# A change to a kernel

A Trainium2 kernel in Tile. Each change is traced through the code before it is run; then its result is given, and at the end why.

## The inputs

From the reference program:

~~~python
D_MODEL = 1024
BATCH = 1
SEQ = 1024
DEPTH = 1
SSM_HEADDIM = 64
SSM_HEADS = 16
SSM_INNER = SSM_HEADS * SSM_HEADDIM
SSM_GROUPS = 2
SSM_HPG = SSM_HEADS // SSM_GROUPS
SSM_STATE = 64
CONV_K = 4
CHUNK = 128
CONV_DIM = SSM_INNER + 2 * SSM_GROUPS * SSM_STATE
ATT_HEADS = 8
ATT_HEADDIM = 128
ATT_INNER = ATT_HEADS * ATT_HEADDIM
Q_BLOCK = 128
N_BRANCHES = 2
EPS = 1e-6
IN_SPLITS = (SSM_INNER, CONV_DIM, SSM_HEADS, ATT_INNER, ATT_INNER, ATT_INNER, ATT_INNER, ATT_HEADS, N_BRANCHES * D_MODEL)
IN_COLS = int(sum(IN_SPLITS))
CHUNK_2 = 64
D_MIX = D_MODEL
HEAD_DIM = 64
ATT_WIDTH = 3 * D_MIX // 8
ATT_HEADS_2 = ATT_WIDTH // HEAD_DIM
ATT_PAST_CHUNKS = 8
ATT_BAND = (ATT_PAST_CHUNKS + 1) * CHUNK_2
REL_CLIP = 128
ML_WIDTH = 3 * D_MIX // 8
ML_HEADS = ML_WIDTH // HEAD_DIM
CONV_WIDTH = 4
GLA_WIDTH = D_MIX - ATT_WIDTH - ML_WIDTH
GLA_HEADS = 4
GLA_DV = GLA_WIDTH // GLA_HEADS
GLA_DK = GLA_DV // 2
GLA_KW = GLA_HEADS * GLA_DK
GLA_RANK = 16
GLA_TAU = 16.0
def setup_inputs(seed=0):
    out = dict(first_inputs(seed))
    for name, value in second_inputs(seed + 1).items():
        if name != "x":
            out[name + "_2"] = value
    return out
def setup_inputs(seed=0):
    import zlib
    import numpy as np
    out = dict(_drawn_inputs(seed))
    spreads = {}
    factors = {'b_ada': 6.868,
     'norm_w': 3.819,
     'conv_b': 8.0,
     'd_skip': 129.427,
     'ssm_norm_w': 5.922,
     'b_gate': 21.34,
     'b_alpha_2': 4.986,
     'rel_bias_2': 8.0,
     'ml_norm_g_2': 3.247}
    for name, (base, spread) in spreads.items():
        noise = np.random.default_rng([zlib.crc32(name.encode()), seed]).standard_normal(out[name].shape)
        drawn = base * np.exp(spread * noise) if base else spread * noise
        out[name] = __import__('jax').numpy.asarray(drawn.astype(out[name].dtype))
    for name, factor in factors.items():
        out[name] = (out[name] * factor).astype(out[name].dtype)
    return out
~~~

## The kernel

This version passes the check below. Parts that the changes do not touch are left out, as marked.

~~~python
from contextlib import ExitStack
import concourse.bass as bass
import concourse.tile as tile
from concourse import mybir
from concourse.masks import make_identity
from concourse._compat import with_exitstack
F32 = mybir.dt.float32
F32R = mybir.dt.float32r
I32 = mybir.dt.int32
RSQ, RSA, RSF = 0x5F1FFFF9 - 2 ** 31, 2.38924456, 0.703952253
RSC = 3.0 / 8 * RSF ** 5
AF = mybir.ActivationFunctionType
ALU = mybir.AluOpType
# ... lines 14 to 21 stand in the diff
BP = 2
# ... lines 23 to 30 stand in the diff
T = 1024
D = 1024
KT = D // P
NT = T // P
EPS = 1e-6
NEG = -1e30
def chain(*gens):
    for g in gens:
        yield from g
def blend(ch, fill, rho):
    tc = tf = 0.0
    ch, fill = iter(ch), iter(fill)
    live = [True, True]
    while any(live):
        i = 1 if live[1] and (not live[0] or tf < tc * rho) else 0
        try:
            d = next((ch, fill)[i]) or 0.0
        except StopIteration:
            live[i] = False
            continue
        if i:
            tf += d
        else:
            tc += d
        yield d
def run_all(g):
    for _ in g:
        pass
# ... lines 59 to 65 left out
):
    nc = tc.nc
    V, A, G, PE, SP = nc.vector, nc.scalar, nc.gpsimd, nc.tensor, nc.sync
    cst = ctx.enter_context(tc.tile_pool(name="cst", bufs=1))
# ... lines 70 to 79 left out
        return dr.tile(list(shape), F32, name=name)
    def acc():
        return ps_a.tile([P, 512], F32, tag="acc", name="acc")
    def psb():
        return ps_b.tile([P, 512], F32, tag="psb", name="psb")
    idf = cst.tile([P, P], F32, name="idf")
# ... lines 86 to 92 left out
    G.affine_select(out=tri_u, in_=ones, pattern=[[1, P]], compare_op=ALU.is_ge, fill=0.0,
                    base=0, channel_multiplier=-1)
    G.affine_select(out=sel, in_=ones, pattern=[[0, P]], compare_op=ALU.is_ge, fill=0.0,
                    base=-(P - 1), channel_multiplier=1)
# ... lines 97 to 106 left out
    at = {}
    o = 0
    for nm, ap in names:
        at[nm] = (o, ap.shape[0])
        o += ap.shape[0]
    def load_cols(pool, dst, parts):
        n = sum(ap.shape[0] for ap in parts)
        rows = pool.tile([n, P], F32, tag="rows", name="rows", bufs=2)
# ... lines 115 to 119 left out
        pt = psb()
        PE.transpose(pt[:, :n], rows, idf[:n, :n])
        V.tensor_copy(out=dst, in_=pt[:, :n])
# ... lines 123 to 143 left out
        A.activation(out=aexp, in_=aexp, func=AF.Exp)
# ... lines 145 to 151 left out
        (lo_eng or V).tensor_tensor(out=lo, in0=src, in1=tsum(hi), op=ALU.subtract)
    def rsqrt(dst, src, scale):
        V.tensor_scalar(out=dst, in0=src, scalar1=scale, scalar2=EPS, op0=ALU.mult, op1=ALU.add)
        G.tensor_tensor(out=dst, in0=dst, in1=mhalf[:, :src.shape[-1]], op=ALU.pow)
    def w_view(W):
        return W.rearrange("(k p) n -> p k n", p=P)
    def wload(W, segs):
        n = sum(s[1] for s in segs)
        res = []
# ... lines 161 to 205 left out
    with tc.tile_pool(name="p0", bufs=1) as p0:
# ... lines 207 to 211 left out
        def x_tile(t):
            xt = stg[1][:, t, :]
            SP.dma_start(out=xt, in_=x[0, t * P:t * P + P, :])
            sq = p0.tile([P, D], F32, tag="sq", name="sq", bufs=1)
# ... lines 216 to 282 left out
        V.tensor_scalar(out=ch, in0=col("c"), scalar1=0.5, scalar2=None, op0=ALU.mult)
        A.activation(out=cs_, in_=ch, func=AF.Tanh)
        V.scalar_tensor_tensor(out=cs_, in0=cs_, scalar=1.0, in1=ch, op0=ALU.add, op1=ALU.mult)
# ... lines 286 to 329 left out
    with tc.tile_pool(name="sc1", bufs=1) as sc:
# ... lines 331 to 341 left out
        V.tensor_scalar(out=cwh, in0=cols1[:, at["conv_b"][0]:at["conv_b"][0] + 50], scalar1=0.5, scalar2=None,
                        op0=ALU.mult)
# ... lines 344 to 354 left out
        def conv_tile(w, ci, tile_i, dst):
# ... lines 356 to 360 left out
            A.activation(out=dst, in_=raw[:, 4:], func=AF.Identity, scale=cwh[:, 10 + 30 + tile_i:10 + 31 + tile_i],
                         bias=cwh[:, tile_i:tile_i + 1])
# ... lines 363 to 456 left out
            S = sc.tile([P, 256], F32, tag="S", name="S", bufs=2)
# ... lines 458 to 464 left out
            def turn(cc):
                pts[cc] = psb()
                for i in range(2):
                    PE.transpose(pts[cc][:, i * P:i * P + P], xs[2 * j + i][:, cc * P:cc * P + P], idf)
# ... lines 469 to 471 left out
                L = sc.tile([P, 4, P], F32, tag="L", name="L", bufs=3)
# ... lines 473 to 585 left out
        pt = psb()
# ... lines 587 to 590 left out
        pt = psb()
        PE.transpose(pt[0:NT, :P], r8, idf)
        r8T = sc.tile([NT, P], F32, name="r8T")
        V.tensor_copy(out=r8T, in_=pt[0:NT, :P])
# ... lines 595 to 603 left out
    V.tensor_scalar(out=bgh, in0=col("b_gate"), scalar1=0.5, scalar2=None, op0=ALU.mult)
# ... lines 605 to 618 left out
    with tc.tile_pool(name="sc2", bufs=1, reuse_waits="tile") as sc:
# ... lines 620 to 647 left out
            vh = sc.tile([P, NT, P], F32R, tag="vh", name="vh", bufs=2)
            vl = sc.tile([P, NT, P], F32R, tag="vl", name="vl", bufs=2)
# ... lines 650 to 655 left out
        def fox_chain(h):
# ... lines 657 to 666 left out
                W = sc.tile([P, T], F32, tag="W", name="W", bufs=3)
# ... lines 668 to 671 left out
                mx = sc.tile([P, 4], F32, tag="mx", name="mx", bufs=4)
# ... lines 673 to 691 left out
            def value(jq):
                op_ = psb()
                oo = op_[:, :256]
                nk = 2 * jq + 2
                pp = {}
                def turn(kp):
                    last = kp == nk // 2 - 1
                    pt = psb()
                    for u in range(2):
                        kb = 2 * kp + u
                        for i in range(2):
                            if last and u == 1 and i == 0:
                                continue
                            PE.transpose(pt[:, u * 256 + i * P:u * 256 + i * P + P],
                                         rows[2 * jq + i][:, kb * P:kb * P + P], idf)
                    ph = sc.tile([P, 512], F32R, tag="ph", name="ph", bufs=2)
                    pl = sc.tile([P, 512], F32R, tag="pl", name="pl", bufs=2)
                    if last:
                        for r in (slice(0, 256), slice(384, 512)):
                            split(pt[:, r], ph[:, r], pl[:, r])
                    else:
                        split(pt, ph, pl)
                    pp[kp] = ph, pl
                def product(kp):
                    last = kp == nk // 2 - 1
                    ph, pl = pp[kp]
                    for u in range(2):
                        kb = 2 * kp + u
                        lo_ = P if (last and u == 1) else 0
                        r = slice(u * 256 + lo_, u * 256 + 256)
                        od = oo[:, lo_:]
                        PE.matmul(od, lhsT=vh[:, kb, :], rhs=ph[:, r], start=kb == 0, stop=False)
                        PE.matmul(od, lhsT=vh[:, kb, :], rhs=pl[:, r], start=False, stop=False)
                        PE.matmul(od, lhsT=vl[:, kb, :], rhs=ph[:, r], start=False, stop=kb == nk - 1)
                for kp in range(nk // 2 + 1):
                    if kp < nk // 2:
                        turn(kp)
                        yield 0.43
                    if kp:
                        product(kp - 1)
                        yield 0.64
                at_ = sc.tile([P, 256], F32, tag="at", name="at", bufs=2)
                SP.dma_start(out=at_, in_=za_d[h * P:h * P + P, jq * 256:jq * 256 + 256])
                V.scalar_tensor_tensor(out=at_, in0=at_, scalar=0.5, in1=oo, op0=ALU.mult, op1=ALU.mult)
                SP.dma_start(out=att_d[h * P:h * P + P, jq * 256:jq * 256 + 256], in_=at_)
            rows = {}
# ... lines 738 to 760 left out
    with tc.tile_pool(name="bp", bufs=1, reuse_waits="tile") as bp:
# ... lines 762 to 796 left out
        with tc.tile_pool(name="sc4", bufs=1, reuse_waits="tile") as sc:
# ... lines 798 to 800 left out
            def bcast(r):
                pr = psb()
# ... lines 803 to 807 left out
            def out_half(half):
# ... lines 809 to 812 left out
                for j in range(4):
                    w = wload(w_out, [(256 * j, 256)])
                    for i in range(2):
# ... lines 816 to 831 left out
                        else:
                            for s_, e_, sc_ in ((s1, V, 1.0), (s2, G, fw)):
                                sq = sc.tile([P, 512], F32, tag="sq", name="sq", bufs=3)
# ... lines 835 to 843 left out
                w_ = sc.tile([P, 4], F32, tag="w_", name="w_", bufs=2)
# ... lines 845 to 850 left out
                pr = bcast(v[:, 4:8])
# ... lines 852 to 857 left out
                pr = bcast(v[:, 0:4])
# ... lines 859 to 894 left out
    s5 = ctx.enter_context(tc.tile_pool(name="s5", bufs=1, reuse_waits="tile"))
# ... lines 896 to 900 left out
    V.tensor_scalar(out=mlc, in0=cols2[:, 32:35], scalar1=0.25, scalar2=None, op0=ALU.mult)
    glc = s5.tile([P, 2], F32, name="glc")
    V.tensor_scalar(out=glc, in0=cols2[:, 35:37], scalar1=0.5, scalar2=None, op0=ALU.mult)
    def row_stage():
        return s5.tile([P, 512], F32, tag="t2", name="t2", bufs=3)
    def gate_ml(i):
        w = wload(W2, [(MO + P * i, P), (MG + P * i, P)])
        t1 = s5.tile([P, T], F32, tag="gt1", name="gt1")
        def ev1(half, ts, pa):
            A.activation(out=t1[:, ts], in_=pa, func=AF.Tanh, scale=0.5)
            V.tensor_scalar(out=t1[:, ts], in0=t1[:, ts], scalar1=1.0, scalar2=mlc[:, i:i + 1], op0=ALU.add,
                            op1=ALU.mult)
        yield from a_form(w, 0, hT, ev1)
        def ev2(half, ts, pa):
            t2 = row_stage()
            A.activation(out=t2, in_=pa, func=AF.Tanh, scale=0.5)
            V.scalar_tensor_tensor(out=t2, in0=t2, scalar=1.0, in1=pa, op0=ALU.add, op1=ALU.mult)
            G.tensor_tensor(out=t2, in0=t2, in1=t1[:, ts], op=ALU.mult)
            SP.dma_start(out=gy_d[384 + i * P:384 + i * P + P, ts], in_=t2)
        yield from a_form(w, 1, hT, ev2)
# ... lines 921 to 928 left out
    def gate_att(i, n):
        w = wload(W2, [(OG + P * i, n * P)])
        for u in range(n):
            yield from silu_gate(w, u, P * (i + u), 0.5)
# ... lines 933 to 939 left out
        A.activation(out=vt[:, :n], in_=ap, func=AF.Copy)
        SP.dma_start(out=dst[t * P:t * P + P, a:a + n], in_=vt[:, :n])
    def ev_g1(t, pa):
        V.tensor_tensor(out=gif[:, t, :], in0=pa[:, 238:250], in1=bg12, op=ALU.add)
        V.tensor_copy(out=gaR[:, t, :], in_=pa[:, 250:266])
# ... lines 945 to 947 left out
        A.activation(out=vt[:, :266], in_=pa[:, :266], func=AF.Copy)
# ... lines 949 to 972 left out
        A.activation(out=u, in_=src, func=AF.Abs)
        A.activation(out=u, in_=u, func=AF.Exp, scale=-1.0)
        V.tensor_scalar(out=q, in0=u, scalar1=2.0, scalar2=None, op0=ALU.add)
        V.reciprocal(out=q, in_=q)
        V.tensor_tensor(out=u, in0=u, in1=q, op=ALU.mult)
        V.tensor_tensor(out=s2, in0=u, in1=u, op=ALU.mult)
        V.tensor_scalar(out=q, in0=s2, scalar1=1.0 / 19, scalar2=None, op0=ALU.mult)
        for i in range(8, 0, -1):
            V.scalar_tensor_tensor(out=q, in0=q, scalar=1.0 / (2 * i + 1), in1=s2, op0=ALU.add, op1=ALU.mult)
        V.scalar_tensor_tensor(out=q, in0=q, scalar=1.0, in1=u, op0=ALU.add, op1=ALU.mult)
        V.tensor_scalar(out=dst, in0=q, scalar1=2.0, scalar2=None, op0=ALU.mult)
# ... lines 984 to 986 left out
        V.tensor_scalar(out=x2, in0=src, scalar1=scale, scalar2=EPS, op0=ALU.mult, op1=ALU.add)
        V.tensor_scalar(out=y.bitcast(I32), in0=x2.bitcast(I32), scalar1=-0.5, scalar2=float(RSQ), op0=ALU.mult,
                        op1=ALU.add)
        V.tensor_tensor(out=a, in0=y, in1=y, op=ALU.mult)
        V.tensor_tensor(out=a, in0=a, in1=x2, op=ALU.mult)
        V.scalar_tensor_tensor(out=y, in0=a, scalar=-RSA, in1=y, op0=ALU.add, op1=ALU.mult)
        V.tensor_tensor(out=a, in0=y, in1=y, op=ALU.mult)
        V.tensor_tensor(out=a, in0=a, in1=x2, op=ALU.mult)
        V.scalar_tensor_tensor(out=a, in0=a, scalar=-10.0 / (3 * RSF ** 2), in1=a, op0=ALU.add, op1=ALU.mult)
        V.scalar_tensor_tensor(out=dst, in0=a, scalar=5.0 / RSF ** 4, in1=y, op0=ALU.add, op1=ALU.mult)
    def head_norm(pool, h, n):
        sq = pool.tile([P, n, 64], F32, tag="hsq", name="hsq", bufs=1)
        ssn = pool.tile([P, n], F32, tag="hss", name="hss", bufs=2)
        A.activation(out=sq, in_=h, func=AF.Square)
        V.tensor_reduce(out=ssn, in_=sq, axis=mybir.AxisListType.X, op=ALU.add)
        rsqrt_v(ssn, ssn, 1.0 / 64)
        V.scalar_tensor_tensor(out=h, in0=h, scalar=RSC, in1=ssn.unsqueeze(2).to_broadcast([P, n, 64]), op0=ALU.mult,
                               op1=ALU.mult)
    c2h = s5.tile([P, 24], F32, name="c2h")
    V.tensor_scalar(out=c2h, in0=cols2[:, 8:32], scalar1=0.5, scalar2=None, op0=ALU.mult)
# ... lines 1007 to 1010 left out
    wj = s5.tile([P, NT, 6], F32, name="wj")
# ... lines 1012 to 1019 left out
        V.tensor_copy(out=fr, in_=gif[:, :, 6:12])
        log1pexp(flat(l1), flat(fr), flat(small("u_")), flat(small("q_")), flat(small("s_")))
        V.scalar_tensor_tensor(out=fr, in0=fr, scalar=0.0, in1=l1, op0=ALU.min, op1=ALU.subtract)
        pt = psb()
# ... lines 1024 to 1026 left out
        V.tensor_copy(out=flat(bR), in_=pt[:, 0:48])
        V.tensor_copy(out=flat(bl), in_=pt[:, 48:96])
        V.tensor_tensor(out=uR, in0=gif[:, :, 0:6], in1=bR, op=ALU.subtract)
        pt = psb()
        PE.transpose(pt[0:48, 0:P], flat(uR), idf)
        uT = s5.tile([48, P], F32, name="uT")
        V.tensor_copy(out=uT, in_=pt[0:48, 0:P])
        cu = s5.tile([48, P], F32, name="cu")
        V.tensor_tensor_scan(out=cu, data0=zrow[0:48, :], data1=uT, initial=-3.0e38, op0=ALU.add, op1=ALU.max)
        pt = psb()
        PE.transpose(pt[:, 0:48], cu, idf[:48, :48])
        cR = small("cR")
        V.tensor_copy(out=flat(cR), in_=pt[:, 0:48])
        pt = psb()
        PE.matmul(pt[:, 0:48], lhsT=sel, rhs=flat(cR), start=True, stop=True)
        ul = small("ul")
        V.tensor_copy(out=flat(ul), in_=pt[:, 0:48])
# ... lines 1044 to 1050 left out
        V.tensor_tensor(out=MR, in0=cR, in1=mp, op=ALU.max)
# ... lines 1052 to 1070 left out
    V.tensor_copy(out=rg[:, 0:512], in_=rel[:, 256:257].to_broadcast([6, 512]))
    G.memset(rg[:, 767:768], 0.0)
    pt = psb()
    for i in range(2):
        PE.transpose(pt[:, 8 * i:8 * i + 6], rel[:, 1 + P * (1 - i):1 + P * (1 - i) + P], idf[:6, :6])
# ... lines 1076 to 1083 left out
    def store_y(pool, pt, k0, n, cs, gated):
        yo = pool.tile([P, n, P], F32, tag="yo", name="yo", bufs=2)
        src = pt[:, :n * P].rearrange("p (i t) -> p i t", i=n)
        if gated:
            SP.dma_start(out=yo, in_=gy_d[k0 * P:(k0 + n) * P, :].rearrange("(i p) t -> p i t", p=P)[:, :, cs])
            V.tensor_tensor(out=yo, in0=yo, in1=src, op=ALU.mult)
# ... lines 1090 to 1103 stand in the diff
        bs = sc
        bq = sc.tile([P, T], F32, name="bq")
# ... lines 1106 to 1112 left out
        def gla_prep():
# ... lines 1114 to 1117 left out
            for half in range(2):
                pt = psb()
                for i in range(4):
                    PE.transpose(pt[0:16, i * P:i * P + P], gaR[:, half * 4 + i, :], idf)
                V.tensor_copy(out=gaT[:, half * 512:half * 512 + 512], in_=pt[0:16, :])
            for half in range(2):
                ts = slice(half * 512, half * 512 + 512)
                pt = psb()
                PE.matmul(pt, lhsT=wal, rhs=gaT[:, ts], start=True, stop=True)
                A.activation(out=la[:, ts], in_=pt, func=AF.Identity, bias=cols2[:, 37:38])
            r_ = [bs.tile([P, T + 4], F32, tag="raw", name="raw", bufs=2)[:, :T] for _ in range(2)]
            log1pexp(bq, la, bq, r_[0], r_[1])
# ... lines 1130 to 1137 left out
        NL = 7
# ... lines 1139 to 1148 left out
        AT = [sc.tile([P, 4, P], F32, name=f"AT{i}") for i in range(2)]
        for i in range(2):
            G.memset(AT[i], 0.0)
        S = sc.tile([P, 256], F32, name="S")
        G.memset(S, 0.0)
        def dense_conv(i):
            w = wload(W2, [(MQ + P * i, P), (MK + P * i, P)])
            for ci, ti in ((0, i), (1, 3 + i)):
                raw = bs.tile([P, T + 4], F32, tag="raw", name="raw", bufs=2)
                dst = bs.tile([P, T], F32, tag="cv", name="cv", bufs=1)
                G.memset(raw[:, 0:4], 0.0)
                def ev(half, ts, pa):
                    A.activation(out=raw[:, 4 + half * 512:4 + half * 512 + 512], in_=pa, func=AF.Copy)
                yield from a_form(w, ci, hT, ev)
                A.activation(out=dst, in_=raw[:, 4:], func=AF.Copy, scale=c2h[:, 18 + ti:19 + ti])
                for j in range(3):
                    V.scalar_tensor_tensor(out=dst, in0=raw[:, 1 + j:1 + j + T],
                                           scalar=c2h[:, 6 * j + ti:6 * j + ti + 1], in1=dst, op0=ALU.mult,
                                           op1=ALU.add)
# ... lines 1168 to 1176 stand in the diff
            SP.dma_start(out=vg, in_=gv_d[cs, :])
            q, k = qk[:, 0, :], qk[:, 1, :]
            E = sc.tile([P, NL, P], F32, tag="E", name="E", bufs=2)
            bc_ = bq[:, cs]
            for l in range(NL):
                s = 64 >> l
                nbk = 64 // s
                bb = bc_.rearrange("p (b s) -> p b s", s=2 * s)
                V.tensor_tensor(out=E[:, l, :].rearrange("p (b s) -> p b s", s=2 * s), in0=bb,
# ... lines 1186 to 1191 stand in the diff
            for l in range(NL):
                s = 64 >> l
                Ev = E[:, l, :].rearrange("p (b z s) -> p b z s", z=2, s=s)
                kv = k.rearrange("p (b z s) -> p b z s", z=2, s=s)
                qv = q.rearrange("p (b z s) -> p b z s", z=2, s=s)
# ... lines 1197 to 1224 stand in the diff
                    l = l0 + u
                    s = 64 >> l
                    nbk = 64 // s
                    PE.matmul(pt[:, u * 256:u * 256 + 256], lhsT=E[:, l, :], rhs=qe[:, :, l, :], start=True,
                              stop=True)
                    V.copy_predicated(
                        out=at_.rearrange("p h (b z s) -> p h b z s", z=2, s=s)[:, :, :, 1, :],
# ... lines 1232 to 1245 stand in the diff
                    V.scalar_tensor_tensor(out=S[r, c_], in0=S[r, c_], scalar=ebt[r, cc:cc + 1],
# ... lines 1247 to 1256 stand in the diff
            run_all(b_form(w1, 266, hT, ev_g1, ts_=tt))
            run_all(b_form(w2, 266, hT, ev_g2, ts_=tt))
        run_all(dense_gqk())
# ... lines 1260 to 1269 stand in the diff
    def dense_band(p):
        w = wload(W2, [(OQ + P * p, P), (OK_ + P * p, P)])
        QS = [bs.tile([P, T], F32R, tag="QS", name="QS", bufs=QK) for _ in range(2)]
        KH = [bs.tile([P, T], F32R, tag="KH", name="KH", bufs=QK) for _ in range(2)]
        KL = [bs.tile([P, T], F32R, tag="KL", name="KL", bufs=QK) for _ in range(2)]
        stk[p] = (QS, KH, KL)
        def evq(half, ts, pa):
            for e in range(2):
                me, ot = slice(64 * e, 64 * e + 64), slice(64 - 64 * e, 128 - 64 * e)
                A.activation(out=QS[e][me, ts], in_=pa[me, :], func=AF.Copy, scale=0.125)
                V.scalar_tensor_tensor(out=QS[e][ot, ts], in0=pa[me, :], scalar=0.125, in1=tsum(QS[e][me, ts]),
                                       op0=ALU.mult, op1=ALU.subtract)
        yield from a_form(w, 0, hT, evq)
        def evk(half, ts, pa):
            for e in range(2):
                me, ot = slice(64 * e, 64 * e + 64), slice(64 - 64 * e, 128 - 64 * e)
                A.activation(out=KH[e][me, ts], in_=pa[me, :], func=AF.Copy)
                A.activation(out=KH[e][ot, ts], in_=pa[me, :], func=AF.Copy)
                V.tensor_tensor(out=KL[e][me, ts], in0=pa[me, :], in1=tsum(KH[e][me, ts]), op=ALU.subtract)
                V.tensor_tensor(out=KL[e][ot, ts], in0=pa[me, :], in1=tsum(KH[e][me, ts]), op=ALU.subtract)
# ... lines 1290 to 1296 stand in the diff
        for a, b in ((0, 512), (512, 640)):
            pt = psb()
            PE.matmul(pt[:, :b - a], lhsT=flip, rhs=hk[:, a:b], start=True, stop=True)
# ... lines 1300 to 1303 left out
    pv = {}
    def band_prep(pool, p):
        for e in range(2):
            bias_table(pool, 2 * p + e)
        vh = pool.tile([P, NT, P], F32R, tag="vh", name="vh")
        vl = pool.tile([P, NT, P], F32R, tag="vl", name="vl")
        for q in range(2):
            vf = wp.tile([P, 4, WID], F32, tag="wst", name="wst", bufs=2)
            r = slice(4 * q, 4 * q + 4)
# ... lines 1313 to 1364 stand in the diff
                    PE.matmul(ie[:, i * 132:i * 132 + 132], lhsT=qk[:, i, :],
# ... lines 1366 to 1374 stand in the diff
                    PE.matmul(sn[:, i * 132:i * 132 + 132], lhsT=krs[:, i * P:i * P + P],
                              rhs=vw[:, 2 * i:2 * i + 2, :].rearrange("p h d -> p (h d)"), start=True, stop=True)
                for h in range(6):
                    r = slice(64 * (h % 2), 64 * (h % 2) + 64)
# ... lines 1379 to 1401 stand in the diff
            return list(reversed(range(NT))) if REV and p == 2 else list(range(NT))
# ... lines 1403 to 1418 stand in the diff
                    b0, b1 = 512 * b, min(n, 512 * b + 512)
                    w_ = b1 - b0
                    for e in range(2):
                        if b == 0 or e == 0:
                            sp_ = psb()
# ... lines 1424 to 1459 stand in the diff
                    r = slice(64 * e, 64 * e + 64)
                    V.tensor_tensor(out=sa[r, :], in0=sa[r, :], in1=oo[r, P * e:P * e + P], op=ALU.mult)
# ... lines 1462 to 1472 stand in the diff
            for i, g in enumerate(cols):
                for k in ks_:
                    hi, lo = wg[g][k // 4]
                    kk = k % 4
                    po = pa[:, 256 * i:256 * i + 256]
# ... lines 1478 to 1491 stand in the diff
                A.activation(out=sq, in_=xr, func=AF.Square, accum_out=fss[:, t:t + 1])
                yield
        fss = sc.tile([P, NT], F32, name="fss")
        fg = s5.tile([P, D], F32, tag="gt1", name="fg")
        def fin_b():
            SP.dma_start(out=fg, in_=final_g_2.rearrange("(a d) -> a d", a=1).to_broadcast([P, D]))
# ... lines 1498 to 1504 stand in the diff
                sq = row_stage()
                r = sc.tile([P, 1], F32, tag="r", name="r", bufs=2)
                A.activation(out=sq, in_=xr, func=AF.Square, accum_out=r)
# ... lines 1508 to 1511 left out
                V.scalar_tensor_tensor(out=xr, in0=xr, scalar=r, in1=fg[:, 512:], op0=ALU.mult, op1=ALU.mult)
# ... lines 1513 to 1528 stand in the diff
            if k in (3, 4, 5):
# ... lines 1530 to 1532 left out
            for half in HORD:
                ts = slice(512 * half, 512 * half + 512)
# ... lines 1535 to 1544 stand in the diff
        "b_gates_2", "conv_w_2", "w_alpha_2", "b_alpha_2", "rel_bias_2", "ml_norm_g_2", "gla_norm_g_2", "w_out_2",
        "final_g_2"]
_OUTS = [((1, 1024, 1024), "float32")]
def kernel(**inputs):
# ... lines 1549 to 1551 left out
    from concourse import mybir as _mybir
    from concourse.bass_utils import run_bass_kernel_spmd as _run
# ... lines 1554 to 1559 left out
    for i, (shape, dtype) in enumerate(_OUTS):
# ... lines 1561 to 1566 left out
~~~

## The check

Each version is built for the chip and then run in the instruction-level simulator with its race detector on. The run must end, and the outputs must be finite and agree with the reference within bounds. A version can fail by a data race, a semaphore race, a deadlock, NaN or inf, wrong values, a read of memory that it has not written, or a refusal by the build. The simulator fills memory that was never written with NaN and refuses most reads of bytes that still belong to an earlier tile. Tile gives a tile its slot at its first write; tiles of one tag take their slots in the order in which the code first writes them, while other ready work may be reordered; a deadlock over slots is found when the kernel is built. The race detector takes semaphore waits and drains, with what follows from them, as order. Queue order serves between TensorE's matmuls and transposes, except in the row-tile case below; on another engine it does not order a compute instruction's write after an earlier compute instruction's read, whatever the distance. It also counts as data races, when nothing orders them, two engines on one PSUM bank and 32-partition quadrant, reads included; two matmuls from different row tiles of one tiling mode into one bank and quadrant; and two Pool instructions in which different Q7 cores both read or both write the same 16 partitions, the cores being counted from each operand's start partition. A wait on an engine's compute instruction covers its earlier compute instructions. Most reads of SBUF or PSUM bytes last written under another tensor's name are refused, padding included.

## Change 1, to the kernel above

~~~diff
--- before.py
+++ after.py
@@ -14,8 +14,8 @@
 PSUM = bass.MemoryType.PSUM
 DRAM = bass.MemoryType.DRAM
 P = 128
-RHO1 = 4.0
-RHO2 = (3.0, 3.0, 3.0, 3.0)
+RHO1 = 3.5
+RHO2 = (2.8, 2.8, 2.8, 2.8)
 QB = 1
 QE = 2
 HOLD = 3
@@ -23,8 +23,11 @@
 ADA = 6
 NP_ = (2, 3, 6, 7)
 GLATE = 2
+RG = 1.8
+RM = 1.8
+RB = (1.5, 1.2, 2.0, 1.0)
 QK = 2
-WB = 3
+WB = 4
 YA = 2
 REV = True
 HORD = (1, 0) if REV else (0, 1)
@@ -1090,14 +1093,27 @@
         else:
             A.activation(out=yo, in_=src, func=AF.Copy)
         SP.dma_start(out=y_d[k0 * P:(k0 + n) * P, :].rearrange("(i p) t -> p i t", p=P)[:, :, cs], in_=yo)
+    def pipe(n, first, pre, main, out):
+        for _ in first:
+            pass
+        for cc in range(n):
+            nxt = pre(cc + 1) if cc + 1 < n else iter(())
+            for i, d in enumerate(main(cc)):
+                yield d
+                next(nxt, None)
+                if cc and i == 1:
+                    yield from out(cc - 1)
+            for _ in nxt:
+                pass
+        yield from out(n - 1)
     def SG():
         return dense_g3(),
     def SM():
-        return dense_band(0), gate_att(0, 2), gate_ml(0)
+        return dense_band(0), gate_att(0, 2), band_prep(sq, 0), gate_ml(0)
     def SB0():
-        return gate_ml(1), dense_band(1)
+        return band_prep(sc, 1), dense_band(1), gate_ml(1)
     def SB1():
-        return gate_att(2, 1), dense_band(2)
+        return band_prep(sq, 2), dense_band(2), gate_att(2, 1)
     def SB2():
         return gate_ml(2),
     with tc.tile_pool(name="s7", bufs=1, reuse_waits="tile") as sc:
@@ -1168,9 +1184,9 @@
                 A.activation(out=raw[:, 4:], in_=dst, func=AF.Tanh)
                 V.scalar_tensor_tensor(out=dst, in0=raw[:, 4:], scalar=1.0, in1=dst, op0=ALU.add, op1=ALU.mult)
                 SP.dma_start(out=mqk_d[ti * P:ti * P + P, :], in_=dst)
-        def gla_chunk(cc):
+        gl = {}
+        def gla_pre(cc):
             cs = slice(cc * P, cc * P + P)
-            at_ = AT[cc % 2]
             qk = sc.tile([P, 2, P], F32, tag="gqk", name="gqk", bufs=2)
             SP.dma_start(out=qk, in_=gqk_d.rearrange("(i p) t -> p i t", p=P)[:, :, cs])
             vg = sc.tile([P, 256], F32, tag="vg", name="vg", bufs=2)
@@ -1186,6 +1202,14 @@
                                 in1=bb[:, :, s - 1:s].to_broadcast([P, nbk, 2 * s]), op=ALU.subtract)
             A.activation(out=E, in_=E, func=AF.Abs)
             A.activation(out=E, in_=E, func=AF.Exp, scale=-1.0)
+            qkd = sc.tile([P, 3, P], F32, tag="qkd", name="qkd", bufs=QE)
+            qx, kd, pr = qkd[:, 0, :], qkd[:, 1, :], qkd[:, 2, :]
+            G.tensor_tensor(out=pr, in0=q, in1=k, op=ALU.mult)
+            if cc:
+                A.activation(out=qx, in_=bc_, func=AF.Exp)
+            if cc < NT - 1:
+                A.activation(out=kd, in_=bc_, func=AF.Exp, scale=-1.0, bias=bq[:, cc * P + P - 1:cc * P + P])
+            yield
             qe = sc.tile([P, 4 * NL * 64], F32, tag="qe", name="qe", bufs=QE).rearrange(
                 "p (h l t) -> p h l t", h=4, l=NL)
             qc = sc.tile([P, NL, 64], F32, tag="qc", name="qc", bufs=QE)
@@ -1197,28 +1221,29 @@
                 V.tensor_tensor(out=Ev[:, :, 0, :], in0=Ev[:, :, 0, :], in1=kv[:, :, 0, :], op=ALU.mult)
                 V.tensor_tensor(out=qc[:, l, :].rearrange("p (b s) -> p b s", s=s), in0=Ev[:, :, 1, :],
                                 in1=qv[:, :, 1, :], op=ALU.mult)
+                if l == 3:
+                    yield
             for h in range(4):
                 G.tensor_scalar(out=qe[:, h], in0=qc, scalar1=hs4[:, h:h + 1], scalar2=0.0, op0=ALU.mult,
                                 op1=ALU.add)
-            qkd = sc.tile([P, 3, P], F32, tag="qkd", name="qkd", bufs=QE)
-            qx, kd, pr = qkd[:, 0, :], qkd[:, 1, :], qkd[:, 2, :]
-            G.tensor_tensor(out=pr, in0=q, in1=k, op=ALU.mult)
-            op_ = psb()
-            oo = op_[:, :256]
             if cc:
-                A.activation(out=qx, in_=bc_, func=AF.Exp)
                 V.tensor_tensor(out=qx, in0=qx, in1=q, op=ALU.mult)
+            if cc < NT - 1:
+                V.tensor_tensor(out=kd, in0=kd, in1=k, op=ALU.mult)
+            gl[cc] = E, qe, qx, kd, pr, vg
+        def gla_main(cc):
+            at_ = AT[cc % 2]
+            E, qe, qx, kd, pr, vg = gl[cc]
             kt = psb()
             PE.matmul(kt[:, P:P + 4], lhsT=pr, rhs=hs4, start=True, stop=True)
             ho = sc.tile([P, 4, 64], F32, tag="ho", name="ho", bufs=2)
             V.tensor_tensor(out=ho, in0=vg.rearrange("p (h d) -> p h d", h=4),
                             in1=kt[:, P:P + 4].unsqueeze(2).to_broadcast([P, 4, 64]), op=ALU.mult)
             if cc < NT - 1:
-                A.activation(out=kd, in_=bc_, func=AF.Exp, scale=-1.0, bias=bq[:, cc * P + P - 1:cc * P + P])
-                V.tensor_tensor(out=kd, in0=kd, in1=k, op=ALU.mult)
                 PE.transpose(kt[:, :P], kd, idf)
                 kr = sc.tile([P, P], F32, tag="kr", name="kr", bufs=1)
                 A.activation(out=kr, in_=kt[:, :P], func=AF.Copy)
+            yield 0.3
             for l0 in range(0, NL, 2):
                 pt = psb()
                 for u in range(min(2, NL - l0)):
@@ -1232,14 +1257,19 @@
                         mask=lm[:, l, :].rearrange("p (b s) -> p b s", s=s).unsqueeze(1).to_broadcast(
                             [P, 4, nbk, s]).bitcast(mybir.dt.uint32),
                         data=pt[:, u * 256:u * 256 + 256].rearrange("p (h b s) -> p h b s", h=4, s=s))
+                yield 0.43 * min(2, NL - l0)
+            if cc < NT - 1:
+                sn = psb()
+                PE.matmul(sn[:, :256], lhsT=kr, rhs=vg, start=True, stop=True)
+                yield 0.43
+            op_ = psb()
+            oo = op_[:, :256]
             if cc:
                 PE.matmul(oo, lhsT=qx, rhs=S, start=True, stop=False)
             for h in range(4):
                 PE.matmul(oo[:, 64 * h:64 * h + 64], lhsT=at_[:, h, :], rhs=vg[:, 64 * h:64 * h + 64],
                           start=cc == 0, stop=cc == 0 or h == 3)
             if cc < NT - 1:
-                sn = psb()
-                PE.matmul(sn[:, :256], lhsT=kr, rhs=vg, start=True, stop=True)
                 for h in range(4):
                     r = slice(32 * h, 32 * h + 32)
                     c_ = slice(64 * h, 64 * h + 64)
@@ -1247,10 +1277,15 @@
                                            in1=sn[r, c_], op0=ALU.mult, op1=ALU.add)
             V.tensor_tensor(out=ho, in0=ho, in1=oo.rearrange("p (h d) -> p h d", h=4), op=ALU.add)
             head_norm(sc, ho, 4)
+            gl[cc] = ho
+            yield 1.3
+        def gla_out(cc):
+            ho = gl[cc]
             pt = psb()
             for i in range(2):
                 PE.transpose(pt[:, i * P:i * P + P], ho[:, 2 * i:2 * i + 2, :].rearrange("p h d -> p (h d)"), idf)
-            return pt
+            store_y(sc, pt, 6, 2, slice(cc * P, cc * P + P), True)
+            yield 0.21
         w1 = wload(W2, [(MV + 146, 238), (MI, 12), (GA, 16)])
         w2 = wload(W2, [(OV + 264, 120), (MV, 146)])
         for tt in (range(0, 4), range(4, 8)):
@@ -1260,10 +1295,11 @@
         gla_prep()
         ml_gates()
         run_all(dense_gv())
+        first = gla_pre(0)
+        next(first)
         run_all(gate_gla())
-        for cc in range(NT):
-            store_y(sc, gla_chunk(cc), 6, 2, slice(cc * P, cc * P + P), True)
-        run_all(chain(dense_conv(0), dense_conv(1), dense_conv(2), *SG()))
+        run_all(blend(pipe(NT, first, gla_pre, gla_main, gla_out),
+                      chain(dense_conv(0), dense_conv(1), dense_conv(2), *SG()), RG))
     sq = ctx.enter_context(tc.tile_pool(name="sq", bufs=1, reuse_waits="tile"))
     bs = sq
     stk = {}
@@ -1290,7 +1326,7 @@
         yield from a_form(w, 1, hT, evk)
     tb = {}
     def bias_table(pool, h):
-        hk = sc.tile([P, 640], F32, tag="W", name="hk", bufs=3)
+        hk = sc.tile([P, 640], F32, tag="W", name="hk", bufs=WB)
         row = rg_d[h:h + 1, 0:640]
         SP.dma_start(out=hk, in_=bass.AP(tensor=row.tensor, offset=row.offset, ap=[[1, P], [1, 640]]))
         t_ = pool.tile([P, 640], F32, tag="tb", name="tb", bufs=2)
@@ -1313,52 +1349,54 @@
             SP.dma_start(out=vf[:, :, :P], in_=av_d.rearrange("(t p) c -> p t c", p=P)[:, r, P * p:P * p + P])
             split(vf[:, :, :P], vh[:, r, :], vl[:, r, :])
         pv[p] = vh, vl
+        yield 0.0
     with tc.tile_pool(name="s6", bufs=1, reuse_waits="tile") as sc:
         msk = sc.tile([P, P], F32, name="msk")
         G.memset(msk, 0.0)
         G.affine_select(out=msk, in_=msk, pattern=[[1, P]], compare_op=ALU.is_ge, fill=NEG, base=0,
                         channel_multiplier=-1)
-        qb = [sc.tile([P, 3, 2, P], F32, name=f"qb{i}") for i in range(QB)]
         va = [sc.tile([P, 6, 66], F32, name=f"va{i}") for i in range(2)]
-        for i in range(QB):
-            G.memset(qb[i], 0.0)
         for i in range(2):
             G.memset(va[i][:, :, 64:66], 1.0)
         st = sc.tile([P, 3, 2, 66], F32, name="st")
         G.memset(st, 0.0)
-        def ml_chunk(cc):
+        ml = {}
+        def ml_pre(cc):
             cs = slice(cc * P, cc * P + P)
-            q2, v2 = qb[cc % QB], va[cc % 2]
+            v2 = va[cc % 2]
             qk = sc.tile([P, 6, P], F32, tag="qk", name="qk", bufs=2)
             SP.dma_start(out=qk, in_=mqk_d.rearrange("(i p) t -> p i t", p=P)[:, :, cs])
             SP.dma_start(out=v2[:, :, 0:64], in_=mv_d[cs, :].rearrange("t (h d) -> t h d", h=6))
             L = sc.tile([P, 6, P], F32, tag="L", name="L", bufs=2)
             SP.dma_start(out=L, in_=nm_d[6 * cc:6 * cc + 6, :].unsqueeze(0).to_broadcast([P, 6, P]))
+            yield
             for h in range(6):
                 V.scalar_tensor_tensor(out=L[:, h, :], in0=L[:, h, :], scalar=uR[:, cc, h:h + 1], in1=msk,
                                        op0=ALU.add, op1=ALU.min)
+                if h == 2:
+                    yield
             A.activation(out=L, in_=L, func=AF.Exp)
-            for e in range(2):
-                r = slice(64 * e, 64 * e + 64)
-                A.activation(out=q2[r, :, e, :], in_=qk[r, 0:3, :], func=AF.Copy)
+            vw = sc.tile([P, 6, 66], F32, tag="vw", name="vw", bufs=2)
+            G.tensor_tensor(out=vw, in0=v2, in1=wj[:, cc].unsqueeze(2).to_broadcast([P, 6, 66]), op=ALU.mult)
+            ml[cc] = qk, v2, L, vw
+        def ml_main(cc):
+            qk, v2, L, vw = ml[cc]
             kr = psb()
             for i in range(3):
                 PE.transpose(kr[:, i * P:i * P + P], qk[:, 3 + i, :], idf)
             krs = sc.tile([P, 384], F32, tag="krs", name="krs", bufs=1)
             A.activation(out=krs, in_=kr[:, :384], func=AF.Copy, scale=0.125)
-            for i in range(3):
+            yield 0.32
+            Lv = L.rearrange("p (i e) t -> p e i t", e=2)
+            for e in range(2):
                 sp_ = psb()
-                PE.matmul(sp_[:, :256], lhsT=qk[:, 3 + i, :], rhs=q2[:, i].rearrange("p h t -> p (h t)"),
-                          start=True, stop=True)
-                Lv = L[:, 2 * i:2 * i + 2, :].rearrange("p h t -> p (h t)")
-                V.scalar_tensor_tensor(out=Lv, in0=sp_[:, :256], scalar=0.125, in1=Lv, op0=ALU.mult, op1=ALU.mult)
-            vw = sc.tile([P, 6, 66], F32, tag="vw", name="vw", bufs=1)
-            V.tensor_tensor(out=vw, in0=v2, in1=wj[:, cc].unsqueeze(2).to_broadcast([P, 6, 66]), op=ALU.mult)
-            ia = psb()
-            for h in range(6):
-                PE.matmul(ia[:, h * 66:h * 66 + 66], lhsT=L[:, h, :], rhs=v2[:, h, :], start=True, stop=True)
+                r = slice(64 * e, 64 * e + 64)
+                for i in range(3):
+                    PE.matmul(sp_[:, i * P:i * P + P], lhsT=qk[r, 3 + i, :], rhs=qk[r, i, :], start=True, stop=True)
+                V.scalar_tensor_tensor(out=Lv[:, e], in0=sp_[:, :384].rearrange("p (i t) -> p i t", i=3), scalar=0.125,
+                                       in1=Lv[:, e], op0=ALU.mult, op1=ALU.mult)
+                yield 0.64
             nu = sc.tile([P, 6, 66], F32, tag="nu", name="nu", bufs=1)
-            iav = ia[:, :396].rearrange("p (h d) -> p h d", h=6)
             if cc:
                 ie = psb()
                 for i in range(3):
@@ -1366,9 +1404,7 @@
                               rhs=st[:, i].rearrange("p h d -> p (h d)"), start=True, stop=True)
                 V.tensor_tensor(out=nu, in0=ie[:, :396].rearrange("p (h d) -> p h d", h=6),
                                 in1=iw[:, cc].unsqueeze(2).to_broadcast([P, 6, 66]), op=ALU.mult)
-                V.tensor_tensor(out=nu, in0=nu, in1=iav, op=ALU.add)
-            else:
-                A.activation(out=nu, in_=iav, func=AF.Copy)
+                yield 0.66
             if cc < NT - 1:
                 sn = psb()
                 for i in range(3):
@@ -1379,23 +1415,32 @@
                     sv = st[r, h // 2, h % 2, :]
                     V.scalar_tensor_tensor(out=sv, in0=sv, scalar=so[r, cc, h:h + 1],
                                            in1=sn[r, h * 66:h * 66 + 66], op0=ALU.mult, op1=ALU.add)
+                yield 0.66
+            ia = psb()
+            for h in range(6):
+                PE.matmul(ia[:, h * 66:h * 66 + 66], lhsT=L[:, h, :], rhs=v2[:, h, :], start=True, stop=True)
+            iav = ia[:, :396].rearrange("p (h d) -> p h d", h=6)
+            if cc:
+                V.tensor_tensor(out=nu, in0=nu, in1=iav, op=ALU.add)
+            else:
+                A.activation(out=nu, in_=iav, func=AF.Copy)
             dn = sc.tile([P, 6], F32, tag="dn", name="dn", bufs=2)
             A.activation(out=dn, in_=nu[:, :, 64:65].rearrange("p h d -> p (h d)"), func=AF.Abs)
             V.tensor_tensor(out=dn, in0=dn, in1=em[:, cc], op=ALU.max)
             V.reciprocal(out=dn, in_=dn)
-            hm = sc.tile([P, 6, 64], F32, tag="hm", name="hm", bufs=1)
+            hm = sc.tile([P, 6, 64], F32, tag="hm", name="hm", bufs=2)
             V.tensor_tensor(out=hm, in0=nu[:, :, 0:64], in1=dn.unsqueeze(2).to_broadcast([P, 6, 64]), op=ALU.mult)
             head_norm(sc, hm, 6)
+            ml[cc] = hm
+            yield 1.3
+        def ml_out(cc):
+            hm = ml[cc]
             pt = psb()
             for i in range(3):
                 PE.transpose(pt[:, i * P:i * P + P], hm[:, 2 * i:2 * i + 2, :].rearrange("p h d -> p (h d)"), idf)
-            return pt
-        for cc in range(NT):
-            store_y(sc, ml_chunk(cc), 3, 3, slice(cc * P, cc * P + P), False)
-        for i, g in enumerate(SM()):
-            if i == BP:
-                band_prep(sq, 0)
-            run_all(g)
+            store_y(sc, pt, 3, 3, slice(cc * P, cc * P + P), False)
+            yield 0.32
+        run_all(blend(pipe(NT, ml_pre(0), ml_pre, ml_main, ml_out), chain(*SM()), RM))
     with tc.tile_pool(name="s8", bufs=1, reuse_waits="tile") as sc:
         ys = {}
         def order(p):
@@ -1403,16 +1448,15 @@
         def put(qt):
             cs = slice(qt * P, qt * P + P)
             split(ys[qt], hT[0][:, 2, cs], hT[1][:, 2, cs])
-        def band_chain(p):
+        def band(p):
             QS, KH, KL = stk[p]
-            if p not in pv:
-                band_prep(sc, p)
             vh, vl = pv[p]
-            for qt in order(p):
+            rows, op = {}, order(p)
+            def soft(qt):
                 n = P * min(5, qt + 1)
                 k0 = (qt + 1) * P - n
                 qsl = slice(qt * P, qt * P + P)
-                rows = [sc.tile([P, 640], F32, tag="W", name="W", bufs=WB) for _ in range(2)]
+                rows[qt] = [sc.tile([P, 640], F32, tag="W", name="W", bufs=WB) for _ in range(2)]
                 mx = [sc.tile([P, 4], F32, tag="mx", name="mx", bufs=4) for _ in range(2)]
                 nb = (n + 511) // 512
                 for b in range(nb):
@@ -1424,36 +1468,53 @@
                         so_ = sp_[:, 256 * b * e:256 * b * e + w_]
                         PE.matmul(so_, lhsT=QS[e][:, qsl], rhs=KH[e][:, k0 + b0:k0 + b1], start=True, stop=False)
                         PE.matmul(so_, lhsT=QS[e][:, qsl], rhs=KL[e][:, k0 + b0:k0 + b1], start=False, stop=True)
-                        V.tensor_tensor_reduce(out=rows[e][:, b0:b1], in0=so_,
+                        V.tensor_tensor_reduce(out=rows[qt][e][:, b0:b1], in0=so_,
                                                in1=tb[2 * p + e][:, 640 - n + b0:640 - n + b1], scale=-1.0,
                                                scalar=mx[e][:, 0:1] if b else -NEG * 10, op0=ALU.add, op1=ALU.min,
                                                accum_out=mx[e][:, b:b + 1])
+                        if b == 0:
+                            yield w_ / 1200
                 for e in range(2):
-                    W, m = rows[e], mx[e]
+                    W, m = rows[qt][e], mx[e]
                     A.activation(out=W[:, :n], in_=W[:, :n], func=AF.Exp, scale=-1.0, bias=m[:, nb - 1:nb],
                                  accum_out=m[:, 2:3])
                     V.reciprocal(out=m[:, 3:4], in_=m[:, 2:3])
                     V.tensor_scalar(out=W[:, :n], in0=W[:, :n], scalar1=m[:, 3:4], scalar2=None, op0=ALU.mult)
+                yield 0.2
+            def value(qt):
+                nk = min(5, qt + 1)
+                kg0 = qt + 1 - nk
+                qsl = slice(qt * P, qt * P + P)
                 op_ = psb()
                 oo = op_[:, :256]
-                nk = n // P
-                for kp in range(0, nk, 2):
+                pp = {}
+                steps = list(range(0, nk, 2))
+                def turn(kp):
                     m = min(2, nk - kp)
                     pt = psb()
                     for u in range(m):
                         for e in range(2):
                             PE.transpose(pt[:, u * 256 + e * P:u * 256 + e * P + P],
-                                         rows[e][:, (kp + u) * P:(kp + u) * P + P], idf)
+                                         rows[qt][e][:, (kp + u) * P:(kp + u) * P + P], idf)
                     ph = sc.tile([P, 512], F32R, tag="ph", name="ph", bufs=2)
                     pl = sc.tile([P, 512], F32R, tag="pl", name="pl", bufs=2)
                     split(pt[:, :256 * m], ph[:, :256 * m], pl[:, :256 * m])
-                    for u in range(m):
+                    pp[kp] = ph, pl
+                def product(kp):
+                    ph, pl = pp[kp]
+                    for u in range(min(2, nk - kp)):
                         kb = kp + u
-                        kg = k0 // P + kb
                         r = slice(u * 256, u * 256 + 256)
-                        PE.matmul(oo, lhsT=vh[:, kg, :], rhs=ph[:, r], start=kb == 0, stop=False)
-                        PE.matmul(oo, lhsT=vh[:, kg, :], rhs=pl[:, r], start=False, stop=False)
-                        PE.matmul(oo, lhsT=vl[:, kg, :], rhs=ph[:, r], start=False, stop=kb == nk - 1)
+                        PE.matmul(oo, lhsT=vh[:, kg0 + kb, :], rhs=ph[:, r], start=kb == 0, stop=False)
+                        PE.matmul(oo, lhsT=vh[:, kg0 + kb, :], rhs=pl[:, r], start=False, stop=False)
+                        PE.matmul(oo, lhsT=vl[:, kg0 + kb, :], rhs=ph[:, r], start=False, stop=kb == nk - 1)
+                for i in range(len(steps) + 1):
+                    if i < len(steps):
+                        turn(steps[i])
+                        yield 0.43
+                    if i:
+                        product(steps[i - 1])
+                        yield 0.64
                 sa = sc.tile([P, P], F32, tag="sa", name="sa", bufs=HOLD + 1)
                 SP.dma_start(out=sa, in_=gy_d[P * p:P * p + P, qsl])
                 for e in range(2):
@@ -1462,11 +1523,20 @@
                 if p < 2:
                     SP.dma_start(out=y_d[P * p:P * p + P, qsl], in_=sa)
                 ys[qt] = sa
-                yield
+            def part(a, b, end=None):
+                if a == 0:
+                    yield from soft(op[0])
+                for i in range(a, b):
+                    if i + 1 < NT:
+                        yield from soft(op[i + 1])
+                    yield from value(op[i])
+                    if end:
+                        end(op[i])
+            return part
         x4_d = dram("x4_d", [T, 512])
         WO = w_out_2[0]
         wg = {}
-        def proj(t, cols):
+        def proj(t, cols, res):
             ts = slice(t * P, t * P + P)
             pa = acc()
             ks_ = [0, 1, 6, 7, 3, 4, 5, 2]
@@ -1478,14 +1548,17 @@
                     PE.matmul(po, lhsT=hT[0][:, k, ts], rhs=hi[:, kk, :256], start=k == 0, stop=False)
                     PE.matmul(po, lhsT=hT[0][:, k, ts], rhs=lo[:, kk, :256], start=False, stop=False)
                     PE.matmul(po, lhsT=hT[1][:, k, ts], rhs=hi[:, kk, :256], start=False, stop=k == 2)
+                    yield 0.32
             xr = sc.tile([P, 512], F32, tag="xr", name="xr", bufs=2)
             SP.dma_start(out=xr, in_=x3_d[ts, 256 * cols[0]:256 * cols[0] + 512])
-            return pa, xr
+            res[:] = pa, xr
         def fin_a():
             for g in (0, 1):
                 wg[g] = wload(WO, [(256 * g, 256)])
             for t in order(2):
-                pa, xr = proj(t, (0, 1))
+                res = []
+                yield from proj(t, (0, 1), res)
+                pa, xr = res
                 V.tensor_tensor(out=xr, in0=xr, in1=pa, op=ALU.add)
                 SP.dma_start(out=x4_d[t * P:t * P + P, :], in_=xr)
                 sq = row_stage()
@@ -1498,7 +1571,9 @@
             for g in (2, 3):
                 wg[g] = wload(WO, [(256 * g, 256)])
             for t in range(NT):
-                pa, xr = proj(t, (2, 3))
+                res = []
+                yield from proj(t, (2, 3), res)
+                pa, xr = res
                 x4 = sc.tile([P, 512], F32, tag="W", name="x4", bufs=WB)
                 SP.dma_start(out=x4, in_=x4_d[t * P:t * P + P, :])
                 V.tensor_tensor(out=xr, in0=xr, in1=pa, op=ALU.add)
@@ -1513,16 +1588,10 @@
                 SP.dma_start(out=out[0, t * P:t * P + P, 0:512], in_=x4)
                 SP.dma_start(out=out[0, t * P:t * P + P, 512:1024], in_=xr)
                 yield
-        run_all(band_chain(0))
-        band_prep(sc, 1)
-        run_all(chain(*SB0()))
-        run_all(band_chain(1))
-        band_prep(sq, 2)
-        run_all(chain(*SB1()))
-        last = band_chain(2)
-        for _ in range(HOLD):
-            next(last)
-        run_all(chain(*SB2()))
+        run_all(blend(band(0)(0, NT), chain(*SB0()), RB[0]))
+        run_all(blend(band(1)(0, NT), chain(*SB1()), RB[1]))
+        last = band(2)
+        run_all(blend(last(0, HOLD), chain(*SB2()), RB[2]))
         for k in (0, 1, 3, 4, 5, 6, 7):
             ya = sc.tile([P, T], F32, tag="ya", name="ya", bufs=YA)
             SP.dma_start(out=ya, in_=y_d[k * P:k * P + P, :])
@@ -1535,10 +1604,7 @@
                 split(ya[:, ts], hT[0][:, k, ts], hT[1][:, k, ts], lo_eng=G if k % 2 else V)
         for qt in order(2)[:HOLD]:
             put(qt)
-        for qt in order(2)[HOLD:]:
-            next(last)
-            put(qt)
-        run_all(fin_a())
+        run_all(blend(last(HOLD, NT, put), fin_a(), RB[3]))
         run_all(fin_b())
 _INS = ["x", "c", "w_ada", "b_ada", "norm_w", "w_in", "conv_w", "conv_b", "dt_bias", "a_log", "d_skip",
         "ssm_norm_w", "b_f", "b_gate", "w_proj_ssm", "w_proj_att", "w_out", "final_norm_w", "norm_g_2", "w_in_2",
~~~

### Trace

1. Hunks in order.
 - Constants: RHO1, RHO2, new RG, RM, RB, and WB 3→4.
 - New `pipe`. The SM/SB lists now contain `band_prep` generators.
 - GLA is split into `gla_pre`, `gla_main`, `gla_out` (tags gqk, vg, E, qkd, qe, qc, ho, kr; PSUM kt, pt, sn, op_). `first` is started before `gate_gla`, then blended with dense_conv and dense_g3.
 - `hk` takes bufs=WB, and `band_prep` yields.
 - mLSTM is split the same way. `qb` is gone, the score matmuls use 64 rows, `vw` is on Pool with bufs 2, and `hm` has bufs 2.
 - Band is split into `soft`, `value`, `part`, blended with the SB lists.
 - `proj` becomes a generator. `fin_a` is blended with the last band and its `put`.

2. `pipe` by hand, n=8. Trip 0: `first` is drained, nxt=pre(1), main(0) advances nxt at each yield, and the rest is drained. Trip 4: pre(5) runs beside main(4), and out(3) runs at i==1. Trip 7: nxt is empty, and out(6) runs at i==1; then out(7). GLA main gives 7 yields (6 on cc=7) and mLSTM main gives 5 on cc=0, so i==1 always occurs. `gl[cc]` changes from tuple to `ho` only at the end of main(cc), before out(cc).

3. Are the GLA slots enough? pre(cc+1) holds the second slot of gqk, vg, E, qkd, qe and qc. pre(cc+2) is only advanced after main(cc) has ended. `ho` has two slots: ho(cc) is written in main's first step and ho(cc-1) is read at i==1, so ho(cc+1) finds ho(cc-1) released. Two suffice everywhere.

4. Who writes qx and kd? For cc=0 qx is not written, and `if cc:` guards its only read. For cc=7 kd is not written, and the transpose is under `cc < NT - 1`. `pr` is written every trip before the kt matmul. pre(0) reads bq, gqk_d and gv_d after `gla_prep` and `run_all(dense_gv())`. The line `run_all(dense_gqk())` precedes too. Nothing is unwritten.

5. `sn` now lives across a yield. It is written by the kr matmul and read by the S update after `op_`. Does the held bank starve anything? The printed filler `dense_conv` evacuates through `a_form`; acc and psb are separate pools. `op_` needs one more bank, and the S update needs nothing further. The older `value` of fox_chain also keeps its output bank over yields beside a transpose tile. The bank count is left out. No printed cycle appears. The oo accumulation group itself is contiguous: start on the qx matmul, then start=False; on cc=0 each head is its own start/stop group.

6. mLSTM scores: `lhsT=qk[r, 3 + i, :], rhs=qk[r, i, :]`, K=64 at start partition 0 or 64, out [128,128] at columns i*128, 1536 bytes, within one bank. Do two row tiles meet in one bank? `sp_ = psb()` is inside `for e`, so e=0 and e=1 have separate live tiles. If a bank is reused, the new tile waits for the Vector read, which itself waited on the earlier matmuls; that is a semaphore path and not merely queue order. The Trainium skill's PSUM page warns of row tiles sharing a bank at one time; this does not happen.

7. Values: head h=2i+e. `Lv` "p (i e) t -> p e i t" at e gives heads e, 2+e, 4+e, three blocks matching columns i. Formerly zero-padded q made the same product, so the result is equal. The Vector instruction has one PSUM input and one SBUF input, legal by the same page. `vw` on Pool reads v2 and wj, both SBUF.

8. mLSTM state: ie reads st before the sv update in every trip, and sn reads krs and vw(cc). `nu` is first written by the ie product for cc>0, or by the copy for cc=0, before the add. va[cc%2]: pre(cc+1) rewrites the buffer of cc-1, whose main has ended. `nu` with one slot is consumed inside its own main. `hm` has two slots against one pending.

9. Band buffers: `dense_band(1)` now runs inside the blend with band(0), and `QK = 2` gives only two slots for QS, KH and KL, all held by p=0. Does this deadlock? QS(1) waits for the last QS(0) read, the matmul of soft(7). Soft(7) needs W, mx, psb and the preceding values. The stalled filler holds acc tiles and weight tiles; band(0) takes neither. `band_prep(sc, 1)` stands before dense_band(1) in SB0, so its hk and psb uses are not behind the stall. gate_ml(1) writes gy_d rows 512 to 639, while band(0) reads rows 0 to 127. No edge returns, so ready band work passes the waiting filler. SB1 has the same shape: dense_band(2) waits on band(1), and gate_att(2,1) writes rows 256 to 383 against reads of 128 to 255.

10. Tag W with four slots: rows(qt) takes two and rows(qt+1) two. An hk between them waits at worst for value(qt), which needs no later W, or is released by its own flip matmuls. Case: rows(qt) a,b, rows(qt+1) a, hk, second hk: the second waits for the first's flip, then rows(qt+1) b follows. hk's destination tb has free slots: s8's for p=1, and for p=2 those of band(0) in sq, already finished. No cycle.

11. `vh, vl = pv[p]` is evaluated at the call: pv[0] from SM, pv[1] from the first blend, pv[2] from the second. `sa` has four slots: three are kept for HOLD, then released by put. Rows of op[3] survive from `last(0, 3)`, whose i=2 ran soft(op[3]).

12. The riskiest read: proj(t) reads `hT[..][:, 2, ts]` and must be traced after put(t). Puts of 7, 6, 5 precede the blend. Band costs from i=3: 3.21+1.05=4.26, then 2.14+0.84, 2.14+0.63, 1.07+0.41, 1.07, total about 12.6. Proj costs 16*0.32=5.12 per tile, with k=2 of the first column at +2.24. The fourth tile (t=4) reaches k=2 at 3*5.12+2.24=17.6. With rho 1.0 the filler runs only while tf<tc≤12.6 or after the chain has ended, and then every put has been traced. The old-data read does not occur. The ya splits of the other k precede.

13. Space: s6 changes by +2560+1600+1536-3072=+2624 bytes, s8 by +2560. The totals cannot be formed from the printed lines.

14. Forecast: no certain fault was found. The riskiest new access is proj's k=2 read, closed by `if i = ...tf < tc * rho` with the costs of step 12. What remains is the QK=2 stall and unseen space. A pass is expected.

Verdict before the run: it passes the check (chance of passing: 73 in 100).

### Result

The version passed the check.

## Why change 1 passed

A near version failed with a data race:

~~~text
PsumBankConflict: PSUM bank conflict (core 0): PE WRITE(psb_13934) and the earlier PE WRITE(psb_13934) both use PSUM bank 7, partitions 0-31, and nothing orders them: the earlier instruction is PE instruction #7650 and engine PE is only synchronized with PE instructions through #7595. PSUM collision: two Tensor Engine matmuls from different row tiles (stationary operands at SBUF partitions 0 and 64, tiling mode 64x128) write the same PSUM bank quadrant (partitions 0-127 and 0-127) without ordering. The PE array runs different row tiles of one tiling mode concurrently; on trn2 this is NRT error 1004 (PSUM_COLLISION) at 4 or more fp32 columns per matmul and silently wrong sums at 1-2 columns.
[cut]
~~~

From that version to this one:

~~~diff
--- before.py
+++ after.py
@@ -1388,12 +1388,13 @@
             A.activation(out=krs, in_=kr[:, :384], func=AF.Copy, scale=0.125)
             yield 0.32
-            for i in range(3):
+            Lv = L.rearrange("p (i e) t -> p e i t", e=2)
+            for e in range(2):
                 sp_ = psb()
-                for e in range(2):
-                    r = slice(64 * e, 64 * e + 64)
-                    PE.matmul(sp_[:, e * P:e * P + P], lhsT=qk[r, 3 + i, :], rhs=qk[r, i, :], start=True, stop=True)
-                Lv = L[:, 2 * i:2 * i + 2, :].rearrange("p h t -> p (h t)")
-                V.scalar_tensor_tensor(out=Lv, in0=sp_[:, :256], scalar=0.125, in1=Lv, op0=ALU.mult, op1=ALU.mult)
-                yield 0.43
+                r = slice(64 * e, 64 * e + 64)
+                for i in range(3):
+                    PE.matmul(sp_[:, i * P:i * P + P], lhsT=qk[r, 3 + i, :], rhs=qk[r, i, :], start=True, stop=True)
+                V.scalar_tensor_tensor(out=Lv[:, e], in0=sp_[:, :384].rearrange("p (i t) -> p i t", i=3), scalar=0.125,
+                                       in1=Lv[:, e], op0=ALU.mult, op1=ALU.mult)
+                yield 0.64
             nu = sc.tile([P, 6, 66], F32, tag="nu", name="nu", bufs=1)
             if cc:
~~~

The score product is where it could most easily have broken. It drops the zero-padded `qb` and multiplies only the rows `r = slice(64 * e, 64 * e + 64)`, so its stationary operands start at partition 0 for e=0 and 64 for e=1. In this version `sp_ = psb()` stands inside `for e in range(2)`. The three matmuls that write one tile all come from one row tile and fill 3 × 128 fp32 columns, 1536 bytes, within one bank. Two live tiles never share a bank. A reused bank is freed only after the Vector read, which waited for the matmuls.

The near version put `sp_ = psb()` inside `for i in range(3)` and wrote both e halves into it, at `sp_[:, e * P:e * P + P]`. Its message names that pattern: two PE writes to PSUM bank 7, stationary operands at partitions 0 and 64, mode 64x128, no order. Disjoint columns did not help. The rule, in the message and on the Trainium skill's PSUM page, is that different row tiles of one mode may not write one bank and quadrant unordered; queue order does not serve.

The kernel before the change used full-height `lhsT=qk[:, 3 + i, :]` against the zero-padded q, so it had no second row tile there. `Lv[:, e]`, heads e, 2+e and 4+e, matches columns i=0, 1, 2.

On a chip. No chip run of this version is shown, and a pass in the simulator leaves that open.

The trace in hindsight. The forecast was right, and step 6 decided it: it found the separate `sp_` for each e and the Vector read that orders a reused bank. Step 7's head mapping and step 12's costs (about 12.6 against 17.6) recount correctly.

Step 4 is false where it says `if cc:` "guards its only read". `qx` has two reads, the Vector multiply in `gla_pre` and `lhsT=qx` in `gla_main`, each under its own `if cc:`, so the finding stands.

Steps 5 and 9 rest on left-out lines: the bank count, `a_form` and the `acc` use. Step 13 could form no total. The pass settles for the build and simulator that the `QK = 2` stall closes no cycle and that the space fits.

To carry over. When a matmul's contraction is cut to 64 partitions at starts 0 and 64, check that the two row tiles of one tiling mode write different PSUM tiles or different quadrants, or that a wait or an explicit drain orders them; disjoint columns of one bank and quadrant and TensorE queue order are not enough.
